# A change to a kernel

A Trainium2 kernel in raw Bass. Each change is traced through the code before it is run; then its result is given, and at the end why.

## The inputs

From the reference program:

~~~python
D_MODEL = 1024
BATCH = 1
SEQ = 512
DEPTH = 2
GRID_W = 64
CTX_LEN = 256
EPS = 1e-6
F32 = jnp.float32
N_EVEN = (DEPTH + 1) // 2
N_ODD = DEPTH // 2
SSD_HEADS = 16
SSD_HEAD_DIM = 64
SSD_INNER = SSD_HEADS * SSD_HEAD_DIM
SSD_GROUPS = 2
SSD_R = SSD_HEADS // SSD_GROUPS
SSD_STATE = 128
SSD_BC = SSD_GROUPS * SSD_STATE
SSD_CHUNK = 128
DT_MIN = 1e-3
DT_MAX = 1e-1
MLSTM_HEADS = 4
MLSTM_QK_DIM = 128
MLSTM_V_DIM = 256
MLSTM_QK = MLSTM_HEADS * MLSTM_QK_DIM
MLSTM_INNER = MLSTM_HEADS * MLSTM_V_DIM
MLSTM_CHUNK = 128
CONV_K = 3
CONV_CH = SSD_INNER + 2 * SSD_BC + 2 * MLSTM_QK
CONV_SPLITS = (SSD_INNER, SSD_BC, SSD_BC, MLSTM_QK, MLSTM_QK)
EVEN_SPLITS = (CONV_CH, SSD_INNER, MLSTM_INNER, MLSTM_INNER, 2 * SSD_HEADS, 2 * MLSTM_HEADS, 2 * MLSTM_HEADS)
EVEN_PROJ = sum(EVEN_SPLITS)
EVEN_MIX = SSD_INNER + MLSTM_INNER
ATT_HEAD_DIM = 64
SWA_HEADS = 8
SWA_KV_HEADS = 2
DENSE_HEADS = 8
DENSE_KV_HEADS = 2
WINDOW = 128
BLOCK = 128
ROPE_THETA = 10000.0
N_GROUPS = 4
~~~

The reference program's inputs, by name, type and shape:

~~~text
x: float32 [1, 512, 1024]
c: float32 [1, 1024]
ctx: float32 [1, 256, 1024]
c_ctx: float32 [1024]
ada_w: float32 [2, 1024, 6144]
ada_b: float32 [2, 6144]
norm1_w: float32 [2, 1024]
norm2_w: float32 [2, 1024]
ev_w_in: float32 [1, 1024, 5680]
ev_conv_w: float32 [1, 3, 2560]
ev_conv_b: float32 [1, 2560]
ev_dt_bias: float32 [1, 2, 16]
ev_a_log: float32 [1, 2, 16]
ev_d_skip: float32 [1, 16]
ev_ssd_norm_w: float32 [1, 1024]
ev_ig_bias: float32 [1, 2, 4]
ev_fg_bias: float32 [1, 2, 4]
ev_mlstm_norm_w: float32 [1, 1024]
ev_w_out: float32 [1, 2048, 1024]
od_w_in: float32 [1, 1024, 1536]
od_sink: float32 [1, 8]
od_q_norm_w: float32 [1, 64]
od_k_norm_w: float32 [1, 64]
od_w_out: float32 [1, 1024, 1024]
moe_w_group: float32 [2, 1024, 4]
moe_w_expert: float32 [2, 1024, 16]
moe_w_gate: float32 [2, 4, 4, 1024, 256]
moe_w_up: float32 [2, 4, 4, 1024, 256]
moe_w_down: float32 [2, 4, 4, 256, 1024]
final_norm_w: float32 [1024]
~~~

## The kernel

This version passes the check below. Parts that the changes do not touch are left out, as marked.

~~~python
from contextlib import ExitStack
import numpy as np
import concourse.bass as bass
from concourse import mybir
from concourse.alu_op_type import AluOpType as ALU
F32 = mybir.dt.float32
BF16 = mybir.dt.bfloat16
I32 = mybir.dt.int32
ACT = mybir.ActivationFunctionType
AX = mybir.AxisListType
P = 128
D = 1024
KD = D // P
# ... lines 14 to 19 left out
BANK = 512
SSD_HEADS, SSD_P, SSD_GROUPS, SSD_STATE = 16, 64, 2, 128
ML_HEADS, ML_QK, ML_V = 4, 128, 256
# ... lines 23 to 47 left out
def load_router(kit, sp, layer):
    for cols, name in ((slice(0, 4), "moe_w_group"), (slice(4, 20), "moe_w_expert")):
        sp.dma_start(kit.wr[:, :, cols], kit.A[name][layer].rearrange("(k p) n -> p k n", p=P)).then_inc(kit.wr_loaded, 16)
class Kit:
# ... lines 52 to 54 left out
        self.consts = self.keep("consts", [P, NCONST])
# ... lines 56 to 64 left out
    def retire(self, prefix, kept=()):
        done = [s for n, s in zip(self.names, self.sems) if n.startswith(prefix) and s not in kept]
        left = [(n, s) for n, s in zip(self.names, self.sems) if s not in done]
        self.names, self.sems = [n for n, _s in left], [s for _n, s in left]
        self.nc.clear_and_free_semaphores(done)
    def dram(self, name, shape, dt=F32):
        return self.nc.dram_tensor(name, shape, dt).ap()
    def keep(self, name, shape, dt=F32):
        return self.stack.enter_context(self.nc.sbuf_tensor(name, shape, dt))
def phase_front(kit):
    nc, A, consts, aT = kit.nc, kit.A, kit.consts, kit.aT
    with ExitStack() as st:
        sb = lambda n, s, d=F32: st.enter_context(nc.sbuf_tensor(f"fr_{n}", s, d))
        ps = lambda n, s: st.enter_context(nc.psum_tensor(f"fr_{n}", s, F32))
# ... lines 79 to 87 left out
        S = lambda n: kit.sem("fr_" + n)
# ... lines 89 to 116 left out
        def _(act):
# ... lines 118 to 137 left out
            def normalise(T):
# ... lines 139 to 141 left out
                nc.scalar.activation(xn[:, T, :], x[:, T, :], ACT.Copy, scale=rs[:, T:T + 1]).then_inc(xn_act, 1)
            def take(T):
                act.wait_ge(x_turned, T + 1)
                nc.scalar.copy(aT[:, 0:KD // 2, T * P:(T + 1) * P], ps_x[T % 2][:, 0:KD // 2, :]).then_inc(act_out, 1)
# ... lines 146 to 155 left out
        def _(dve):
# ... lines 157 to 160 left out
            def square(T):
# ... lines 162 to 166 left out
                V.tensor_reduce(ss[:, T:T + 1], junk2[:, :], AX.X, ALU.add).then_inc(ss_dve, 1)
# ... lines 168 to 226 left out
        last = nc.tensor.matmul(out[32 * j:32 * j + 32, :], ccol[:, k, :], w[:, j * BANK:(j + 1) * BANK],
                                start=(k == 0), stop=(k == KD - 1))
# ... lines 229 to 260 left out
    kit.w_tail = scope.enter_context(kit.nc.sbuf_tensor("ie_w_tail", [P, KD, TAILW], F32))
    kit.mixed = scope.enter_context(kit.nc.sbuf_tensor("ie_mixed", [P, 3 * KH * TH], F32))
    high = kit.room[:, GATE_COLS * TOK:]
    kit.w_conv = [high[:, h * KD * 2 * P:(h + 1) * KD * 2 * P].rearrange("p (k n) -> p k n", k=KD) for h in range(2)]
    kit.ada_acc1 = high[:, 2 * KD * 2 * P:2 * KD * 2 * P + ADA_W]
    kit.tail_clear, kit.tail_loaded = kit.sem("ie_tail_clear"), kit.sem("ie_tail_loaded")
    kit.w_loaded = [kit.sem(f"ie_w_loaded{h}") for h in range(2)]
# ... lines 268 to 275 left out
    kit.clear_first, kit.load_first = clear_first, load_first
def phase_in_even(kit):
    nc, A, consts, aT, pcol = kit.nc, kit.A, kit.consts, kit.aT, kit.pcol
# ... lines 279 to 294 left out
    with ExitStack() as st:
        sb = lambda n, s, d=F32: st.enter_context(nc.sbuf_tensor(f"ie_{n}", s, d))
# ... lines 297 to 334 left out
        S = lambda n: kit.sem("ie_" + n)
# ... lines 336 to 353 left out
        kit.z_stored = z_stored = [S(f"z_stored{s}") for s in range(4)]
        kit.z_all = 16 * ZBLOCKS
# ... lines 356 to 487 left out
        def _(sp):
            small = [(sc["bias"][:, :], A["ev_dt_bias"].rearrange("a d h -> (a d h)")), (sc["alog"][:, :], A["ev_a_log"].rearrange("a d h -> (a d h)")),
# ... lines 490 to 495 left out
            for q in range(2, PAIRS):
# ... lines 497 to 499 left out
                for s in range(4):
                    sp.dma_start(y_rows[:, at[i - 1]:at[i], 4 * h + s, :], zeros.unsqueeze(1).to_broadcast([P, at[i] - at[i - 1], BANK // 4])).then_inc(y_cleared, 16)
# ... lines 502 to 736 left out
        def _(act):
            def soft(n0, n1, asked):
# ... lines 739 to 741 left out
                for dst, src, func, scale in steps[n0:n1]:
                    nc.scalar.activation(dst[:, :], src[:, :], func, scale=scale).then_inc(act_gave, 1)
            for k in BY_ACT:
                for cond, a, b in ((1, 0, CTX), (0, CTX, TOK)):
                    scale, bias = scale_of(cond, k)
                    last = nc.scalar.activation(aT[:, k, a:b], aT[:, k, a:b], ACT.Identity, scale=scale, bias=bias)
                last.then_inc(aT_act, 1)
            def x1(q):
# ... lines 750 to 762 left out
                nc.scalar.copy(dst, region(q, 0)).then_inc(x1_taken, 1)
# ... lines 764 to 822 left out
        def _(dve):
# ... lines 824 to 826 left out
            for k in range(KD):
                if k not in BY_ACT:
                    for cond, a, b in ((1, 0, CTX), (0, CTX, TOK)):
                        scale, bias = scale_of(cond, k)
# ... lines 831 to 992 left out
    after = kit.room5[:, 2 * (NT + 1) * D:RING * SLOT]
    kit.room, kit.beside = after[:, 0:20 * TOK], after[:, 20 * TOK:20 * TOK + 2 * BANK]
# ... lines 995 to 1003 left out
    kit.rc_tiles = {n: [] for n, _shape in shapes}
# ... lines 1005 to 1007 left out
    kit.rc_loaded = {n: [kit.sem(f"rc_{n}_loaded{d}") for d in range(2)] for n in kit.rc_tiles}
# ... lines 1009 to 1018 left out
def phase_recurrent(kit):
    nc, consts = kit.nc, kit.consts
    HD, MV = SSD_HEADS * SSD_P, ML_HEADS * ML_V
# ... lines 1022 to 1030 left out
    with ExitStack() as st:
        sb = lambda n, s: st.enter_context(nc.sbuf_tensor(f"rc_{n}", s, F32))
        two = lambda n, s: [sb(f"{n}{d}", s) for d in range(2)]
        ps = lambda n, s: st.enter_context(nc.psum_tensor(f"rc_{n}", s, F32))
# ... lines 1035 to 1042 left out
        ps_a, ps_n, ps_s = ps("ps_a", [P, HD]), ps("ps_n", [P, ML_HEADS, BANK]), ps("ps_s", [P, 2 * BANK])
        across = lambda a, n: ps_s[:, a:a + n * P].rearrange("p (g l) -> p g l", l=P)
        qk, cb, cbm = across(0, ML_HEADS), across(BANK, SSD_GROUPS), across(BANK + SSD_GROUPS * P, SSD_GROUPS)
        S = lambda n: kit.sem("rc_" + n)
# ... lines 1047 to 1055 left out
        y_last, kit.wr_loaded = S("y_last"), S("wr_loaded")
        first_skip, first_gated, first_squared, first_mean, first_root = (
            S(n) for n in ("first_skip", "first_gated", "first_squared", "first_mean", "first_root"))
        kit.first_loaded = first_loaded = S("first_loaded")
# ... lines 1060 to 1113 left out
        def _(pool):
# ... lines 1115 to 1158 left out
            def add_skip():
                heads = kit.xs[:, :].rearrange("p (h x) -> p h x", x=SSD_P)
                pool.wait_ge(first_loaded, 64)
                G.tensor_tensor(heads, heads, kit.dsk[:, :].unsqueeze(2).to_broadcast([P, SSD_HEADS, SSD_P]), ALU.mult).then_inc(first_skip, 1)
# ... lines 1163 to 1184 left out
        def _(act):
            ACTV = nc.scalar.activation
            ACTV(neg[:, :, :], kit.tokM[:, :, 0:NML], ACT.Copy, scale=-1.0).then_inc(neg_ready, 1)
            def decays_m(n):
# ... lines 1189 to 1196 left out
                ACTV(pt[d][:, :, :], pt[d][:, :, :], ACT.Exp, scale=-1.0).then_inc(pexp_ready, 1)
# ... lines 1198 to 1203 left out
            def decays_s(n):
                d = n % 2
                act.wait_ge(relu_done, 2 * n + 2)
                ACTV(mt[d][:, :, :], mt[d][:, :, :], ACT.Exp, scale=-1.0).then_inc(exp_ready, 1)
# ... lines 1208 to 1308 left out
        def _(dve):
# ... lines 1310 to 1312 left out
            def mask_scores(n):
# ... lines 1314 to 1316 left out
                TT(cbm, cb, mask.unsqueeze(1).to_broadcast([P, SSD_GROUPS, P]), ALU.mult).then_inc(cbm_ready, 1)
                STT(qk, qk, float(ML_QK) ** -0.5, mask.unsqueeze(1).to_broadcast([P, ML_HEADS, P]), ALU.mult, ALU.mult).then_inc(cbm_ready, 1)
# ... lines 1319 to 1330 left out
            def take_yoff(n):
# ... lines 1332 to 1335 left out
                TT(heads(y_place(n)), heads(ps_a[:, :]), kit.tokS[:, T, 64 + 16 * d:80 + 16 * d].unsqueeze(2).to_broadcast([P, SSD_HEADS, SSD_P]),
                   ALU.mult).then_inc(yoff_taken, 1)
            def invert(n):
                d, T = STEPS[n]
                dve.wait_ge(num_ready, n + 1)
                TT(den[d][:, :], ps_n[:, :, ML_V], kit.tokM[:, T, 96 + 4 * d:100 + 4 * d], ALU.max).then_inc(den_ready, 1)
# ... lines 1342 to 1410 left out
def phase_out(kit, layer, sources, w_out, K, h_out):
    nc, A, consts = kit.nc, kit.A, kit.consts
    even = layer == 0
# ... lines 1414 to 1418 left out
    count = len(tiles)
    PIECE = 2
    begin_weights(kit, layer)
    with ExitStack() as st:
        sb = lambda n, s, d=F32: st.enter_context(nc.sbuf_tensor(f"po{layer}_{n}", s, d))
        ps = lambda n, s: st.enter_context(nc.psum_tensor(f"po{layer}_{n}", s, F32))
        w = kit.room5[:, 2 * (NT + 1) * D:RING * SLOT].rearrange("p (k d) -> p k d", d=D) if even else None
# ... lines 1426 to 1428 left out
        yT = [sb(f"yT{j}", [P, K, P]) for j in range(2)] if even else None
        n1 = sb("n1", [P, D])
        tT = kit.yacc[:, NT, :].rearrange("p (k q) -> p k q", q=P) if even else sb("tT", [P, KD, P])
        junk = sb("junk", [P, D])
        junk2 = kit.hacc[:, NT, :] if even else junk
        ss, rs = sb("ss", [P, 8]), sb("rs", [P, 8])
        s2, r2 = sb("s2", [P, 2]), sb("r2", [P, count])
        wr, wr_loaded = kit.wr, kit.wr_loaded
# ... lines 1437 to 1446 stand in the diff
        ps_y = ps("ps_y", [P, D])
        ps_r = ps("ps_r", [P, BANK])
        S = lambda n: kit.sem(f"po{layer}_" + n)
        w_loaded, w_act, w_dve = [S(f"w_loaded{q}") for q in range(K // PIECE)], S("w_act"), S("w_dve")
        gate_loaded, mod_loaded, s2_ready = ([S(f"{n}{s}") for s in range(len(sources))] for n in ("gate_loaded", "mod_loaded", "s2_ready"))
        in_loaded, in_free, h_loaded = S("in_loaded"), S("in_free"), [S(f"h_loaded{j}") for j in range(2)]
        skip_ready, yg_ready, squared, ss_ready, rs_half, rs_ready, mix_ready = (
            S(n) for n in ("skip_ready", "yg_ready", "squared", "ss_ready", "rs_half", "rs_ready", "mix_ready"))
        turned, yT_act, yT_dve, y_ready, gated, h_ready, sq_ready, r2_half, r2_ready, tm_ready, t_ready = (
            S(n) for n in ("turned", "yT_act", "yT_dve", "y_ready", "gated", "h_ready", "sq_ready", "r2_half", "r2_ready", "tm_ready", "t_ready"))
# ... lines 1457 to 1462 stand in the diff
        block = st.enter_context(nc.Block(no_gpsimd_drain=True))
        def rows_here(eng, n):
# ... lines 1465 to 1471 left out
        def _(sp):
            if even:
                w_view = w_out.rearrange("(k p) n -> p k n", p=P)
            def load_in(n):
                T = tiles[n][3]
                rows_T = slice(T * P, (T + 1) * P)
                if even:
# ... lines 1479 to 1489 left out
            def early_rows(n):
                sp.wait_ge(t_stored[n % 2], n // 2 * 16 + 16)
                load_early(kit, sp, layer, n)
            if even:
# ... lines 1494 to 1496 left out
            for n in range(1, count):
                if n + 1 < count:
                    load_in(n + 1)
                load_h(n)
                if not even:
                    for piece in range(3 * (n - 1), 3 * n):
                        load_early(kit, sp, layer, piece)
                elif n >= 2:
                    early_rows(n - 2)
            if even:
                early_rows(count - 2)
        @block.gpsimd
        def _(pool):
# ... lines 1510 to 1517 left out
            def load_table():
                if even:
# ... lines 1520 to 1523 left out
            def prepare(n):
                rows_here(pool, n)
                G.tensor_tensor(xs[:, :].rearrange("p (h x) -> p h x", x=SSD_P), xs[:, :].rearrange("p (h x) -> p h x", x=SSD_P),
                                dsk[:, :].unsqueeze(2).to_broadcast([P, SSD_HEADS, SSD_P]), ALU.mult).then_inc(skip_ready, 1)
                pool.wait_ge(skip_ready, n * 2 - 1)
                G.tensor_tensor(yrow(n), yrow(n), xs[:, :], ALU.add).then_inc(skip_ready, 1)
            def store(n):
# ... lines 1531 to 1534 left out
                if n >= 2:
                    pool.wait_ge(t_stored[n % 2], n // 2 * 16)
                pool.dma_start(kit.t[rows_T, :], yrow(n)).then_inc(t_stored[n % 2], 16)
            if even:
                prepare(1)
            load_table()
            for done in (("ie_", "rc_") if even else ("io_", "at_")):
                kit.retire(done, (kit.wr_loaded, kit.first_loaded))
            for n in range(count):
                if even and n + 2 < count:
                    prepare(n + 2)
                store(n)
            if even:
                pool.wait_ge(tab_loaded, 32)
            for j in range(2):
                pool.wait_ge(h_stored[j], 16 * (count // 2))
        @block.scalar
        def _(act):
# ... lines 1553 to 1571 left out
            def take_turned(n):
                act.wait_ge(turned, n + 1)
                nc.scalar.copy(yT[n % 2][:, 0:K // 2, :], ps_t[:, 0:K // 2, :]).then_inc(yT_act, 1)
# ... lines 1575 to 1582 stand in the diff
                    act.wait_ge(sq_ready, n)
                ACTV(junk2[:, :], h[n % 2][:, :], ACT.Square, accum_out=s2[:, 0:1]).then_inc(sq_ready, 1)
            def root(n):
                act.wait_ge(r2_half, n + 1)
                nc.scalar.sqrt(r2[:, n:n + 1], s2[:, 1:2]).then_inc(r2_ready, 1)
            if even:
                take_turned(0)
                for k in range(K // 2):
                    if k % PIECE == 0:
                        act.wait_ge(w_loaded[k // PIECE], 16)
                    ACTV(w[:, k, :], w[:, k, :], ACT.Copy, scale=kit.pcol[:, COL_SSD + k:COL_SSD + k + 1]).then_inc(w_act, 1)
                prepare(1)
# ... lines 1595 to 1610 stand in the diff
            TT, TS, STT = V.tensor_tensor, V.tensor_scalar, V.scalar_tensor_tensor
            ch = Chain(dve, chain_v)
            def prepare(n):
# ... lines 1614 to 1617 left out
                scale(n, ss)
            def scale(n, sums):
# ... lines 1620 to 1632 left out
            def take_turned(n):
                dve.wait_ge(turned, n + 1)
                V.tensor_copy(yT[n % 2][:, K // 2:K, :], ps_t[:, K // 2:K, :]).then_inc(yT_dve, 1)
# ... lines 1636 to 1648 left out
            def norm(n):
                s = tiles[n][2]
                if n == 0 or tiles[n - 1][2] != s:
                    dve.wait_ge(mod_loaded[s], 48 if s == 0 else 32)
                    STT(sc2[s][:, :], sc2[s][:, :], 1.0, w2[:, :], ALU.add, ALU.mult).then_inc(s2_ready[s], 1)
                dve.wait_ge(sq_ready, n + 1)
                ch(TS(s2[:, 0:1], s2[:, 0:1], 1.0 / D, EPS, ALU.mult, ALU.add))
                V.reciprocal(s2[:, 1:2], s2[:, 0:1]).then_inc(r2_half, 1)
                dve.wait_ge(r2_ready, n + 1)
                dve.wait_ge(s2_ready[s], 1)
                STT(n1[:, :], h[n % 2][:, :], r2[:, n:n + 1], sc2[s][:, :], ALU.mult, ALU.mult).then_inc(tm_ready, 1)
                dve.wait_ge(tm_ready, n + 1)
                TT(yrow(n).rearrange("p (k q) -> p k q", q=P), n1[:, :].rearrange("p (q k) -> p k q", q=P),
                   sh2[s][:, :].rearrange("p (q k) -> p k q", q=P), ALU.add).then_inc(t_ready, 1)
            def fold_router():
                dve.wait_ge(cols_turned, 1)
# ... lines 1665 to 1676 stand in the diff
                ch(V.tensor_copy(shift[:, :, :].rearrange("p s n -> p (s n)"), ps_r[:, BANK - 20 * len(sources):BANK]))
                dve.sem_inc(cols_out, 1)
            def take_logits(n):
                s = tiles[n][2]
                dve.wait_ge(logits_done, n + 1)
                dve.wait_ge(r2_ready, n + 1)
                STT(kit.logits[:, n, :], ps_r[:, 0:20], r2[:, n:n + 1], shift[:, s, :], ALU.mult, ALU.add).then_inc(logits_out, 1)
            if even:
# ... lines 1685 to 1692 left out
            for n in range(count):
                if even and n + 1 < count:
                    take_turned(n + 1)
# ... lines 1696 to 1716 stand in the diff
        def _(pe):
            def turn(n):
                pe.wait_ge(mix_ready, n + 1)
                if n >= 3:
                    pe.wait_ge(tT_ready, n - 2)
                for k in range(K):
                    rows = yrow(n) if k < KD else hrow(n)
                    last = nc.tensor.transpose(ps_t[:, k, :], rows[:, k % KD * P:(k % KD + 1) * P], consts[:, 0:P])
                last.then_inc(turned, 1)
            def product(n, c):
                if even and c == 0:
# ... lines 1728 to 1731 left out
                for k in range(K):
                    if n == 0 and c == 0:
                        pe.wait_ge(kit.ow_loaded[k], 32)
                    last = nc.tensor.matmul(ps_y[:, c * BANK:(c + 1) * BANK], yT[n % 2][:, k, :] if even else kit.oT[:, k, n * P:(n + 1) * P], (w[:, k] if even else kit.ow[k])[:, c * BANK:(c + 1) * BANK],
# ... lines 1736 to 1750 left out
            def turn_t(n):
                pe.wait_ge(h_ready, 2 * n + 2)
                if even and n + 1 < count:
                    pe.wait_ge(yT_act, min(n + 3, count))
                    pe.wait_ge(yT_dve, min(n + 3, count))
                elif n and n + 1 < count:
                    pe.wait_ge(tT_ready, n)
                for k in range(KD):
                    last = nc.tensor.transpose(ps_t[:, KD + k, :], h[n % 2][:, k * P:(k + 1) * P], consts[:, 0:P])
                last.then_inc(t_turned, 1)
            def turn_columns():
                pe.wait_ge(cols_loaded, 16 * NV)
                nc.tensor.transpose(ps_r[:, 32:32 + NV * KD], vec[:, :], consts[0:NV * KD, 0:NV * KD]).then_inc(cols_turned, 1)
            def sum_shift():
                pe.wait_ge(part_ready, 1)
                nc.tensor.matmul(ps_r[:, BANK - 20 * len(sources):BANK], consts[:, C_ONE:C_ONE + P], part[:, :, :].rearrange("p s n -> p (s n)"),
                                 start=True, stop=True).then_inc(part_summed, 1)
            def logits(n):
                pe.wait_ge(tT_ready, n + 1)
                s = tiles[n][2]
                pe.wait_ge(wrs_ready, s + 1)
# ... lines 1772 to 1786 stand in the diff
                        sum_shift()
                    product(n, 1)
# ... lines 1789 to 1792 left out
                elif n and n + 1 < count:
                    product(n, 0)
                    if n == 2:
                        sum_shift()
# ... lines 1797 to 1806 stand in the diff
                    turn(1)
                else:
# ... lines 1809 to 1818 stand in the diff
LANES = P // LANE
RING = 5
MAXGEN = 16
class Places:
    def __init__(self, tiles, fixed, strips, order, ring):
        self.fixed, self.strips, self.order = fixed, strips, order
        self.items = [q for q in order for _ in range(strips[q])]
        assert len(strips) == NEXP and len(self.items) % LANES == 0 and sorted(order) == [q for q in range(NEXP) if strips[q]]
        self.passes = len(self.items) // LANES
        self.first = {q: self.items.index(q) // LANES for q in order}
        self.last = {q: (len(self.items) - 1 - self.items[::-1].index(q)) // LANES for q in order}
        self.base = [LANE * self.items.index(q) if strips[q] else 0 for q in range(NEXP)]
# ... lines 1831 to 1835 left out
        self.before = {q: turns[i - RING] if i >= RING else None for i, q in enumerate(turns)}
# ... lines 1837 to 1841 left out
        rows, price, most = tiles * P * 2, sorted(LANE * n + 1 for n in strips), 0
# ... lines 1843 to 1846 left out
        rest, others = tiles * P * 2 - LANE * sum(strips[:fixed]), NEXP - fixed
        assert rest > others * LANE * strips[fixed] and set(self.items[0:LANES]) == {0}
# ... lines 1849 to 1859 left out
def host_route():
# ... lines 1861 to 1867 left out
    for layer, places in enumerate(PLACES):
# ... lines 1869 to 1871 left out
        r[:, at + 2 * NEXP:at + 3 * NEXP] = [LANE * n for n in places.strips]
    return r
def route_stage(kit, layer, tile0, N, st, ps_one, ps_two):
    nc, consts = kit.nc, kit.consts
    NQ, NE = 2 * N, NCK + 1
    places = PLACES[layer]
    sb = lambda n, s, d=F32: st.enter_context(nc.sbuf_tensor(f"rt{layer}_{n}", s, d))
# ... lines 1879 to 1881 left out
    prod = sb("prod", [P, N, 4, 4])
    full = [sb(f"full{a}", [P, N, NEXP]) for a in range(2)]
    slots = sb("slots", [P, N, NEXP])
    both = sb("both", [P, N, NEXP], BF16)
# ... lines 1886 to 1894 left out
    kit.late_hot = late_hot
# ... lines 1896 to 1902 left out
    S = lambda n: kit.sem(f"rt{layer}_" + n)
    exp_asked, exp_given, chosen, counted, spread, placed, given, listed = (
        S(n) for n in ("exp_asked", "exp_given", "chosen", "counted", "spread", "placed", "given", "listed"))
# ... lines 1906 to 1908 left out
        S(n) for n in ("ids0_ready", "hot0_ready", "first_listed", "first_ready", "planned", "weighed"))
    kit.planned, kit.weighed = planned, weighed
    def sync(sp):
        for tiles_stored in kit.t_stored:
            sp.wait_ge(tiles_stored, 16 * (N // 2))
        for piece in range(EARLY[layer], 3 * places.fixed):
            load_early(kit, sp, layer, piece)
# ... lines 1916 to 1929 left out
    def gpsimd(pool):
# ... lines 1931 to 1933 left out
        for tiles_stored in kit.t_stored:
# ... lines 1935 to 1938 left out
        G.tensor_tensor(ids[:, :, 1, :], past[:, :, :], tab[:, R_TILE + 2 * tile0:R_TILE + 2 * tile0 + NQ].unsqueeze(2).to_broadcast([P, NQ, NE]), ALU.mult).then_inc(given, 1)
# ... lines 1940 to 1946 left out
    def scalar_late(act):
        act.wait_ge(spread, 1)
        nc.scalar.activation(ids[:, :, 0, :], past[:, :, :], ACT.Copy, scale=tab[:, R_PART:R_PART + 1]).then_inc(given_act, 1)
# ... lines 1950 to 1972 left out
    def vector(dve):
        V = nc.vector
        TT, TS, STT, RED = V.tensor_tensor, V.tensor_scalar, V.scalar_tensor_tensor, V.tensor_reduce
# ... lines 1976 to 2007 left out
        TT(hot0[:, :, :], tab[:, R_ROW:R_ROW + P].unsqueeze(1).to_broadcast([P, N, P]), key0[:, :].unsqueeze(2).to_broadcast([P, N, P]), ALU.is_equal).then_inc(hot0_ready, 1)
# ... lines 2009 to 2045 left out
        TT(row_hot[:, :, :], tab[:, R_ROW:R_ROW + P].unsqueeze(1).to_broadcast([P, NQ, P]), row[:, :].unsqueeze(2).to_broadcast([P, NQ, P]), ALU.is_equal).then_inc(placed, 1)
        ch(TT(cmp[:, :, :], tab[:, R_NUM:R_NUM + MAXGEN].unsqueeze(2).to_broadcast([P, MAXGEN, NEXP]),
              end[:, :].unsqueeze(1).to_broadcast([P, MAXGEN, NEXP]), ALU.is_ge))
        ch(RED(cexp[:, :], cmp[:, :, :], AX.X, ALU.add))
# ... lines 2050 to 2068 left out
    def weigh(dve):
        V = nc.vector
        TT, TS, RED = V.tensor_tensor, V.tensor_scalar, V.tensor_reduce
        ch = kit.route_chain
        dve.wait_ge(exp_given, 2)
        ch(RED(pg[:, :, 0], ex[:, :, :], AX.X, ALU.add))
# ... lines 2075 to 2079 left out
        ch(TT(hot, tab[:, R_ROW:R_ROW + P].unsqueeze(1).to_broadcast([P, 2 * LATE, P]),
              within[:, :, :].rearrange("p t a -> p (t a)").unsqueeze(2).to_broadcast([P, 2 * LATE, P]), ALU.is_equal))
        ch(TT(hot, hot, kit.wts[:, 0:LATE, :].rearrange("p t a -> p (t a)").unsqueeze(2).to_broadcast([P, 2 * LATE, P]), ALU.mult))
# ... lines 2083 to 2087 left out
def begin_weights(kit, layer):
    A = kit.A
    GU = 2 * KD * FF
    kit.wgu = [kit.slot[s][:, 0:GU].rearrange("p (c k f) -> p c k f", c=2, k=KD) for s in range(RING)]
    kit.wd = [kit.slot[s][:, GU:GU + FF // P * D].rearrange("p (k d) -> p k d", d=D) for s in range(RING)]
    kit.wgu_loaded, kit.wd_loaded = ([kit.sem(f"ex{layer}_{n}{j}") for j in range(RING)] for n in ("wgu_loaded", "wd_loaded"))
    kit.w_views = [A[n][layer].rearrange("g e (p k) f -> (g e) p k f", p=P) for n in ("moe_w_gate", "moe_w_up", "moe_w_down")]
# ... lines 2095 to 2101 left out
    kit.load_c, kit.load_gu, kit.load_d = load_c, load_gu, load_d
def load_early(kit, sp, layer, piece):
    q, c = piece // 3, piece % 3
# ... lines 2105 to 2110 left out
    kit.xg = [scope.enter_context(nc.sbuf_tensor(f"ex{layer}_xg{j}", [P, D], F32)) for j in range(2)]
    kit.x_loaded = [kit.sem(f"ex{layer}_x_loaded{j}") for j in range(2)]
# ... lines 2113 to 2115 left out
    kit.gather_pass = gather_pass
def phase_experts(kit, layer, tile0, N):
    nc, A, consts = kit.nc, kit.A, kit.consts
# ... lines 2119 to 2125 left out
    with ExitStack() as st:
        sb = lambda n, s, d=F32: st.enter_context(nc.sbuf_tensor(f"ex{layer}_{n}", s, d))
        ps = lambda n, s: st.enter_context(nc.psum_tensor(f"ex{layer}_{n}", s, F32))
# ... lines 2129 to 2134 left out
        ps_gu = [ps(f"ps_gu{j}", [P, 2, FF]) for j in range(2)]
        ps_h, ps_x, ps_d = ps("ps_h", [P, 2, FF]), ps("ps_x", [P, KD, P]), ps("ps_d", [P, D])
        S = lambda n: kit.sem(f"ex{layer}_" + n)
        passed, whole_free = S("passed"), S("whole_free")
        late_turned, late_taken = S("late_turned"), S("late_taken")
        kit.late_summed = late_summed = S("late_summed")
# ... lines 2141 to 2148 left out
        kit.late_sum = late_sum
# ... lines 2150 to 2180 left out
        def _(pool):
# ... lines 2182 to 2191 left out
                                        in_offset=bass.IndirectOffsetOnAxis(ap=idx[:, 0:1], axis=0)).then_inc(x_loaded[WB], 16)
            pool.wait_ge(kit.planned, 2)
            pool.wait_ge(y_stored[LB], held[LB] * 16)
# ... lines 2195 to 2200 stand in the diff
                    kit.gather_final(pool, t)
        @block.tensor
        def _(pe):
# ... lines 2204 to 2310 left out
        def _(act):
            def take_x(c, s, whole=False):
                act.wait_ge(x_turned, c + 1)
                half = KD if whole else KD // 2
                nc.scalar.copy(xT[s][:, 0:half, :], ps_x[:, 0:half, :]).then_inc(xT_act, 1)
# ... lines 2316 to 2318 left out
            def give(c, s, stored, at=None):
                act.wait_ge(d_ready, c + 1)
                if layer == 0:
                    if stored is not None:
                        act.wait_ge(y_stored[s], stored)
                    nc.scalar.copy(y[s][:, 0:BANK], ps_d[:, 0:BANK]).then_inc(y_act, 1)
# ... lines 2325 to 2344 left out
            nc.scalar.copy(late_w[:, :, :].rearrange("p t q -> p (t q)"), ps_late[:, 0:LATE * P]).then_inc(late_taken, 1)
            if layer == 0:
                act.wait_ge(kit.cy_loaded[0], 32)
                act.wait_ge(kit.weighed, 2)
                nc.scalar.activation(kit.cya[0][:, :], kit.cya[0][:, :], ACT.Copy, scale=kit.wts[:, 0, 0:1]).then_inc(late_taken, 1)
# ... lines 2350 to 2416 left out
    sb = lambda n, s: scope.enter_context(nc.sbuf_tensor(f"fn_{n}", s, F32))
    kit.fx, kit.fgate, kit.fw = sb("x", [P, NT - CT, D]), sb("gate", [P, D]), sb("w", [P, D])
    over = kit.room5[:, 2 * SLOT:4 * SLOT].rearrange("p (a t d) -> p a t d", a=3, d=D)
    kit.fya, kit.fyb, kit.fxn = over[:, 0, :, :], over[:, 1, :, :], over[:, 2, :, :]
    kit.fx_loaded, kit.frow_loaded = kit.sem("fn_x_loaded"), kit.sem("fn_row_loaded")
    kit.fya_loaded, kit.fyb_loaded = ([kit.sem(f"fn_{n}{t}") for t in range(NT - CT)] for n in ("ya_loaded", "yb_loaded"))
# ... lines 2423 to 2431 left out
    kit.load_final_row, kit.load_final, kit.gather_final = load_first, load_rows, gather_rows
def last_stage(kit, st):
    nc = kit.nc
    N = NT - CT
    x, fw = kit.fx, kit.fw
    sb = lambda n, s: st.enter_context(nc.sbuf_tensor(f"fn_{n}", s, F32))
    ya, yb, xn = kit.fya, kit.fyb, kit.fxn
    junk, ss, rs = sb("junk", [P, D]), sb("ss", [P, N]), sb("rs", [P, N])
    S = lambda n: kit.sem("fn_" + n)
    ya_loaded, yb_loaded = kit.fya_loaded, kit.fyb_loaded
    summed, h_ready, squared, mean_ready, rs_ready, xn_ready, stored, warm = (
        S(n) for n in ("summed", "h_ready", "squared", "mean_ready", "rs_ready", "xn_ready", "stored", "warm"))
    kit.late_added = h_ready
# ... lines 2445 to 2467 left out
    def vector(dve):
        V = nc.vector
        TT, TS, STT = V.tensor_tensor, V.tensor_scalar, V.scalar_tensor_tensor
# ... lines 2471 to 2474 left out
        def norm(t):
            dve.wait_ge(squared, t + 1)
            TS(ss[:, t:t + 1], ss[:, t:t + 1], 1.0 / D, EPS, ALU.mult, ALU.add).then_inc(mean_ready, 1)
            dve.wait_ge(mean_ready, 2 * t + 1)
            V.reciprocal(ss[:, t:t + 1], ss[:, t:t + 1]).then_inc(mean_ready, 1)
            dve.wait_ge(rs_ready, t + 1)
            STT(xn[:, t, :], x[:, t, :], rs[:, t:t + 1], fw[:, :], ALU.mult, ALU.mult).then_inc(xn_ready, 1)
# ... lines 2482 to 2493 left out
    kit.final = {"scalar": scalar, "add": add, "vector": vector, "sync": sync}
HD, HEADS, KVH = 64, 8, 2
# ... lines 2496 to 2509 left out
    sb = lambda n, s: scope.enter_context(nc.sbuf_tensor(f"io_{n}", s, F32))
    kit.od_w = kit.room5[:, 2 * SLOT:4 * SLOT].rearrange("p (k n) -> p k n", n=QKV)
    kit.odd_slots = (2, 3)
    kit.wn_row, kit.rope = sb("wn_row", [P, 2, HD]), sb("rope", [P, NT - CT, NROPE])
    kit.cya, kit.cyb = [sb("ya0", [P, D])], [sb("yb0", [P, D])]
    kit.cx, kit.cgate = [sb(f"x{j}", [P, D]) for j in range(3)], [sb(f"gate{s}", [P, D]) for s in range(2)]
    S = lambda n: kit.sem("io_" + n)
    kit.od_loaded, kit.small_loaded, kit.gate_loaded = [S(f"od_loaded{c}") for c in range(3)], S("small_loaded"), S("gate_loaded")
# ... lines 2518 to 2541 left out
def phase_in_odd(kit):
# ... lines 2543 to 2545 left out
    with ExitStack() as st:
        sb = lambda n, s, d=F32: st.enter_context(nc.sbuf_tensor(f"io_{n}", s, d))
        ps = lambda n, s: st.enter_context(nc.psum_tensor(f"io_{n}", s, F32))
# ... lines 2549 to 2590 left out
        def _(pool):
# ... lines 2592 to 2600 left out
            for j, heads in enumerate((slice(0, HEADS), slice(HEADS, NR))):
                nc.gpsimd.tensor_copy(wn[:, heads, :], wn_row[:, j, :].unsqueeze(1).to_broadcast([P, heads.stop - heads.start, HD])).then_inc(wn_ready, 1)
# ... lines 2603 to 2673 left out
        def _(act):
            ACTV = nc.scalar.activation
            def scale_first(n):
                j = n % RING
                act.wait_ge(y_loaded[j], n // RING * 32 + 32)
                ACTV(ya[j][:, :], ya[j][:, :], ACT.Copy, scale=kit.wts[:, n, 0:1]).then_inc(first_scaled, 1)
            def norm(n):
                j = n % RING
                if n == 0:
                    act.sem_inc(first_scaled, 1)
                elif n != 1:
                    scale_first(n)
                act.wait_ge(h_ready, n + 1)
                if n:
                    act.wait_ge(sq_ready, n)
                ACTV(junk[:, :], x[j][:, :], ACT.Square, accum_out=css[:, j, 0:1]).then_inc(sq_ready, 1)
                act.wait_ge(rc_half, n + 1)
                nc.scalar.sqrt(crs[:, j:j + 1], css[:, j, 1:2]).then_inc(rc_ready, 1)
                act.wait_ge(rc_ready, n + 1)
                ACTV(xn[j][:, :], x[j][:, :], ACT.Copy, scale=crs[:, j:j + 1]).then_inc(xn_ready, 1)
# ... lines 2694 to 2704 left out
            for T in range(NT):
# ... lines 2706 to 2710 left out
                nc.scalar.copy(proj[:, T, :].rearrange("p (a n) -> p a n", a=2)[:, :, 512:768], ps_kv(T)[:, :].rearrange("p (a n) -> p a n", a=2)).then_inc(taken[KV], 1)
                if T >= CT:
                    act.wait_ge(done[QS], T - CT + 1)
                    nc.scalar.copy(proj[:, T, 0:512], ps_w[QS][:, :]).then_inc(taken[QS], 1)
                if CT <= T < NT - 1:
                    take_x(T + 1)
                if T >= CT:
                    act.wait_ge(done[QD], T - CT + 1)
                    nc.scalar.copy(proj[:, T, HALF_W:HALF_W + 512], ps_w[QD][:, :]).then_inc(taken[QD], 1)
# ... lines 2720 to 2722 left out
                if T > CT:
                    act.wait_ge(q_turned, T - CT)
                    nc.scalar.copy(qT[:, T - 1 - CT, :, :], ps_q[:, :, :]).then_inc(q_taken, 1)
            act.wait_ge(q_turned, NT - CT)
            nc.scalar.copy(qT[:, NT - 1 - CT, :, :], ps_q[:, :, :]).then_inc(q_taken, 1)
        @block.vector
        def _(dve):
# ... lines 2730 to 2733 left out
            def norm(n):
                j, s = n % RING, 0 if n < CT else 1
                if n == 0:
                    dve.sem_inc(summed, 2)
                    dve.sem_inc(h_ready, 1)
                else:
                    dve.wait_ge(y_loaded[j], n // RING * 32 + 32)
                    dve.wait_ge(first_scaled, n + 1)
                    STT(ya[j][:, :], yb[j][:, :], kit.wts[:, n, 1:2], ya[j][:, :], ALU.mult, ALU.add).then_inc(summed, 1)
                    dve.wait_ge(summed, n * 2 + 1)
                    TT(ya[j][:, :], ya[j][:, :], gate[s][:, :], ALU.mult).then_inc(summed, 1)
                    dve.wait_ge(summed, n * 2 + 2)
                    dve.wait_ge(x_loaded[j], n // RING * 16 + 16)
                    TT(x[j][:, :], x[j][:, :], ya[j][:, :], ALU.add).then_inc(h_ready, 1)
                dve.wait_ge(sq_ready, n + 1)
                ch(TS(css[:, j, 0:1], css[:, j, 0:1], 1.0 / D, EPS, ALU.mult, ALU.add))
                V.reciprocal(css[:, j, 1:2], css[:, j, 0:1]).then_inc(rc_half, 1)
# ... lines 2751 to 2812 left out
def phase_attention(kit):
# ... lines 2814 to 2825 left out
    with ExitStack() as st:
        sb = lambda n, s, d=F32: st.enter_context(nc.sbuf_tensor(f"at_{n}", s, d))
        ps = lambda n, s: st.enter_context(nc.psum_tensor(f"at_{n}", s, F32))
# ... lines 2829 to 2835 left out
        ps_s = [ps(f"ps_s{u}", [P, 2 * BANK]) for u in range(2)]
        ps_t = [ps(f"ps_t{b}", [P, BANK]) for b in range(3)]
# ... lines 2838 to 2869 left out
        def _(pool):
# ... lines 2871 to 2879 left out
            G.tensor_copy(sel[:, :, :, :], consts[0:8, 0:8].rearrange("k (u j) -> k j u", j=4).unsqueeze(3).to_broadcast([8, 4, 2, HD])).then_inc(sel_ready, 1)
# ... lines 2881 to 2963 left out
        def _(act):
# ... lines 2965 to 2979 left out
            def copy(g):
                i, kind, j = GROUPS[g]
                tiles = halves(i, kind)[0]
                for u in range(2):
                    what = ("t", g, u, 0)
                    act.wait_ge(t_ready, place[what] + 1)
                    nc.scalar.copy(pT[g // 4 % 2][u][:, 0:len(tiles), j, :], ps_t[place[what] % 3][:, 0:len(tiles) * P].rearrange("p (t q) -> p t q", q=P)).then_inc(t_act, 1)
            def take_spread(b):
# ... lines 2988 to 2991 left out
                nc.scalar.copy(rec_b[:, :], ps_t[place[what] % 3][:, :]).then_inc(t_act, 1)
# ... lines 2993 to 3002 left out
        def _(dve):
# ... lines 3004 to 3028 left out
            def copy(g, u):
                i, kind, j = GROUPS[g]
                tiles = halves(i, kind)[1]
                what = ("t", g, u, 1)
                dve.wait_ge(t_ready, place[what] + 1)
                V.tensor_copy(pT[g // 4 % 2][u][:, tiles[0]:tiles[-1] + 1, j, :], ps_t[place[what] % 3][:, 0:len(tiles) * P].rearrange("p (t q) -> p t q", q=P)).then_inc(t_dve, 1)
# ... lines 3035 to 3040 left out
            def take_rec(b):
                what = ("rec", b)
                dve.wait_ge(t_ready, place[what] + 1)
                V.tensor_copy(rec_t[:, :], ps_t[place[what] % 3][0:8, 0:P]).then_inc(t_dve, 1)
# ... lines 3045 to 3069 left out
def program(nc, A, out):
    with ExitStack() as stack:
# ... lines 3072 to 3085 left out
        def hold(scope, name, shape):
            return scope.enter_context(nc.sbuf_tensor(name, shape, F32))
# ... lines 3088 to 3132 left out
def kernel(**inputs):
# ... lines 3134 to 3140 left out
    for name in _INS + list(tables):
        a = tables[name] if name in tables else _np.ascontiguousarray(inputs[name])
        arrays[f"in_{name}_dram"] = a
        A[name] = nc.dram_tensor(f"in_{name}_dram", a.shape, _mybir.dt.from_np(a.dtype), kind="ExternalInput").ap()
# ... lines 3145 to 3148 left out
~~~

## The check

Each version is built for the chip and then run in the instruction-level simulator with its race detector on. The run must end, and the outputs must be finite and agree with the reference within bounds. A version can fail by a data race, a semaphore race, a deadlock, NaN or inf, wrong values, a read of memory that it has not written, or a refusal by the build. The simulator fills memory that was never written with NaN and refuses most reads of bytes that still belong to an earlier tile.

## Change 1, to the kernel above

~~~diff
--- before.py
+++ after.py
@@ -1437,10 +1437,13 @@
         NV = 1 + 2 * len(sources)
         NSRC = len(sources)
         vec = kit.tokS[0:NV * KD, 0, :] if even else sb("vec", [NV * KD, P])
-        small = kit.tokM[:, :, :].rearrange("p t c -> p (t c)") if even else sb("small", [P, 5 * P])
+        small = kit.tokM[:, :, :].rearrange("p t c -> p (t c)") if even else sb("small", [P, 6 * P])
         piece = lambda a, *shape: small[:, a:a + int(np.prod(shape))].rearrange("p (a b) -> p a b", b=shape[1])
         vcol, part, shift = piece(0, NV, KD), piece(40, NSRC, 20), piece(80, NSRC, 20)
-        prod, wrs = piece(120, KD, 20), [piece(280 + 160 * s, KD, 20) for s in range(NSRC)]
+        wrs = [piece(120 + 32 * KD * s, KD, 32) for s in range(NSRC)]
+        prod = kit.tokS[:, 1:3, :].rearrange("p t c -> p (t c)")[:, 0:KD * 20].rearrange("p (k n) -> p k n", n=20) if even else piece(376, KD, 20)
+        strips = kit.tokS[:, 3, :] if even else small[:, 536:536 + P]
+        fold = kit.tokS[:, 4, 0:20] if even else small[:, 664:684]
         if even:
             xs, zo, dsk = kit.xs, kit.zo, kit.dsk
         ps_t = ps("ps_t", [P, 2 * KD, P])
@@ -1457,6 +1460,7 @@
         h_stored, t_stored = ([S(f"{n}{j}") for j in range(2)] for n in ("h_stored", "t_stored"))
         kit.t_stored = t_stored
         t_turned, tT_ready, logits_done, logits_out = S("t_turned"), S("tT_ready"), S("logits_done"), S("logits_out")
+        strips_done, strips_out = S("strips_done"), S("strips_out")
         chain_v = S("chain_v")
         cols_loaded, cols_turned, cols_out, part_ready, part_summed, wrs_ready, tab_loaded = (
             S(n) for n in ("cols_loaded", "cols_turned", "cols_out", "part_ready", "part_summed", "wrs_ready", "tab_loaded"))
@@ -1575,8 +1579,13 @@
             def take_t(n):
                 act.wait_ge(t_turned, n + 1)
                 if n:
+                    act.wait_ge(strips_done, n)
+                nc.scalar.copy(tT[:, :, :], ps_t[:, KD:2 * KD, :]).then_inc(tT_ready, 1)
+            def take_strips(n):
+                act.wait_ge(strips_done, n + 1)
+                if n:
                     act.wait_ge(logits_done, n)
-                nc.scalar.copy(tT[:, :, :], ps_t[:, KD:2 * KD, :]).then_inc(tT_ready, 1)
+                nc.scalar.copy(strips, ps_r[:, P:2 * P]).then_inc(strips_out, 1)
             def square(n):
                 act.wait_ge(h_ready, 2 * n + 2)
                 if n:
@@ -1595,16 +1604,22 @@
             for n in range(count):
                 if even and n >= 2:
                     take_t(n - 2)
+                if even and n > 2:
+                    take_strips(n - 2)
                 if even and n + 1 < count:
                     take_turned(n + 1)
                 if even and n + 2 < count:
                     prepare(n + 2)
+                if even and n == 2:
+                    take_strips(0)
                 if n and (not even or n + 1 == count):
                     take_t(n - 1)
+                    take_strips(n - 1)
                 square(n)
                 if n + 1 == count:
                     take_t(n)
                 root(n)
+            take_strips(count - 1)
         @block.vector
         def _(dve):
             V = nc.vector
@@ -1665,12 +1680,14 @@
                 ch(V.tensor_copy(vcol[:, :, :].rearrange("p v k -> p (v k)"), ps_r[:, 32:32 + NV * KD]))
                 dve.sem_inc(cols_out, 1)
                 dve.wait_ge(wr_loaded, 32)
+                V.tensor_reduce(fold, consts[:, 0:P].rearrange("p (j n) -> p n j", n=32)[:, 0:20, :], AX.X, ALU.add)
                 for s in range(len(sources)):
                     scale, add = vcol[:, 1 + 2 * s, :], vcol[:, 2 + 2 * s, :]
                     ch(STT(scale, scale, 1.0, vcol[:, 0, :], ALU.add, ALU.mult))
                     ch(TT(prod[:, :, :], wr[:, :, :], add.unsqueeze(2).to_broadcast([P, KD, 20]), ALU.mult))
                     ch(V.tensor_reduce(part[:, s, :], prod[:, :, :].rearrange("p k n -> p n k"), AX.X, ALU.add))
-                    TT(wrs[s][:, :, :], wr[:, :, :], scale.unsqueeze(2).to_broadcast([P, KD, 20]), ALU.mult).then_inc(wrs_ready, 1)
+                    V.memset(wrs[s][:, :, 20:32], 0.0)
+                    TT(wrs[s][:, :, 0:20], wr[:, :, :], scale.unsqueeze(2).to_broadcast([P, KD, 20]), ALU.mult).then_inc(wrs_ready, 1)
                 dve.sem_inc(part_ready, 1)
             def take_shift():
                 dve.wait_ge(part_summed, 1)
@@ -1696,21 +1713,21 @@
                 gates(n, 0)
                 if n == (2 if even else 1):
                     take_shift()
-                if even and n >= 3:
+                if not even and n >= 2:
                     take_logits(n - 2)
                 if even and n + 2 < count:
                     prepare(n + 2)
                 if even and n == 1:
                     fold_router()
                 gates(n, 1)
+                if even and n >= 3:
+                    take_logits(n - 2)
+                if not even and n == 0:
+                    fold_router()
+                norm(n)
                 if even and n == 2:
                     take_logits(0)
                 if n + 1 == count:
-                    take_logits(n - 1)
-                if not even and n == 0:
-                    fold_router()
-                norm(n)
-                if not even and 0 < n < count - 1:
                     take_logits(n - 1)
             take_logits(count - 1)
         @block.tensor
@@ -1772,15 +1789,24 @@
                 if n == 0:
                     pe.wait_ge(cols_out, 2)
                 else:
+                    pe.wait_ge(strips_out, n)
+                    pe.wait_ge(logits_out, n - 1)
+                for k in range(KD):
+                    j = k % 4
+                    last = nc.tensor.matmul(ps_r[32 * j:32 * j + 32, P:2 * P], wrs[s][:, k, :], tT[:, k, :], start=(k < 4), stop=(k >= 4))
+                last.then_inc(strips_done, 1)
+            def fold_logits(n):
+                pe.wait_ge(strips_out, n + 1)
+                if n:
                     pe.wait_ge(logits_out, n)
-                for k in range(KD):
-                    last = nc.tensor.matmul(ps_r[:, 0:20], tT[:, k, :], wrs[s][:, k, :], start=(k == 0), stop=(k == KD - 1))
-                last.then_inc(logits_done, 1)
+                nc.tensor.matmul(ps_r[:, 0:20], strips, fold, start=True, stop=True).then_inc(logits_done, 1)
             if even:
                 turn(0)
             for n in range(count):
                 if not even:
                     product(n, 0)
+                    if n >= 2:
+                        fold_logits(n - 2)
                     if n:
                         turn_t(n - 1)
                     if n == 1:
@@ -1797,10 +1823,14 @@
                     elif n > 2:
                         logits(n - 2)
                     turn(n + 1)
+                    if n > 2:
+                        fold_logits(n - 2)
                     product(n, 1)
                     if n == 2:
                         logits(0)
                     turn_t(n - 1)
+                    if n == 2:
+                        fold_logits(0)
                 elif n == 0:
                     first_product()
                     turn_columns()
@@ -1809,10 +1839,13 @@
                     product(n, 0)
                     logits(n - 2)
                     turn_t(n - 1)
+                    fold_logits(n - 2)
                     product(n, 1)
                     logits(n - 1)
+            fold_logits(count - 2)
             turn_t(count - 1)
             logits(count - 1)
+            fold_logits(count - 1)
 NGRP, EPG, FF = 4, 4, 256
 NEXP = NGRP * EPG
 LANE = 32
@@ -2195,6 +2228,7 @@
             wait_alone(pool, y_stored[WB], n * 16 + held[WB] * 16, passed)
             if layer == 0:
                 kit.gather_odd(pool, 0)
+                kit.retire("po0_", kit.t_stored)
                 pool.wait_ge(y_stored[LB], held[LB] * 16 + 16)
             else:
                 for t in range(NT - CT):
~~~

### Trace

1. The diff, hunk by hunk.
- H1: `small` grows to 6·P (odd); `wrs` becomes [P, KD, 32]; `prod` moves; new SBUF views `strips`, `fold` (in `kit.tokS` when even).
- H2: semaphores `strips_done`, `strips_out`.
- H3: ACT `take_t` waits on `strips_done`; new `take_strips` copies `ps_r[:, 128:256]` to `strips`.
- H4: ACT order of `take_strips`.
- H5: DVE builds `fold`, memsets `wrs[s][:, :, 20:32]`.
- H6: DVE `take_logits` moved.
- H7: PE `logits` writes four 32-partition strips of `ps_r[:, 128:256]`; new `fold_logits` writes `ps_r[:, 0:20]`.
- H8 to H10: `fold_logits` calls in PE order.
- H11: `kit.retire("po0_", kit.t_stored)` on Pool in the layer 0 experts.

2. Layout. With NSRC = 2 (even), `wrs[0]` is `small[120:376]` and `wrs[1]` is 376:632; the old layout reached 280+320 = 600. The width of `tokM` is left out. In the odd layer `prod` is 376:536, `strips` 536:664, `fold` 664:684 of 768. This is disjoint only if NSRC = 1 there; `sources` is left out. In the even layer `vec` is `tokS[:, 0]`, `prod` rows 1 and 2, `strips` row 3, `fold` row 4: disjoint among themselves.

3. Arithmetic. `matmul(ps_r[32j:32j+32, 128:256], wrs[s][:, k, :], tT[:, k, :])` has K = 128, M = 32, N = 128. Quadrant j sums k = j (`start`) and k = j+4 (`stop`). The Trainium skill, "PSUM — Partial Sum Buffer", states that a first matmul clears bits over its bank only in the quadrants it writes, so the four groups stay independent. `fold[p, n]` is the sum over j of `ident[p, 32j+n]`, which is 1 where p mod 32 = n. Then `strips.T @ fold` gives [token, 20] summed over the strips. Rows 20 to 31 of each strip come from memset zeros. The values agree with the old logits.

4. Are `fold` and the memset ordered before PE reads them? Both are DVE instructions issued before the `TT(...).then_inc(wrs_ready, 1)`, with no increment of their own. `logits` waits `wrs_ready >= s + 1`, and several chained DVE instructions lie between `fold` and that `TT`. The memset directly precedes the `TT` and writes other bytes. The DVE queue is strict FIFO; the reader is covered by the later increment on that engine. A small doubt remains here.

5. The new hazard: `ps_r` is [P, 512] fp32, one 2 KiB bank. The same PSUM page warns that any two of TensorE, ScalarE and VectorE on one bank and quadrant collide, even at disjoint columns and even read against read. All logits accesses now cover all 128 partitions:
- PE write L(n) = `logits(n)`, columns 128:256;
- ACT read S(n) = `take_strips(n)`, columns 128:256;
- PE write F(n) = `fold_logits(n)`, columns 0:20;
- DVE read T(n) = `take_logits(n)`, columns 0:20.
Before the change the chain was strict: L(n) waited `logits_out >= n`, so T(n−1) had finished.

6. The chain now. S(n) waits `strips_done >= n+1` (after L(n)) and `logits_done >= n` (after F(n−1)). F(n) waits `strips_out >= n+1` and `logits_out >= n`. T(n) waits `logits_done >= n+1`. L(n) waits `strips_out >= n` and `logits_out >= n - 1`, which means T(n−2) only. Are L(n) and S(n) ordered against T(n−1)? No direct wait does it, so each trip has to be traced for an indirect one.

7. Odd layer, middle trips. PE trip m: `product(m, 0)`, F(m−2), `turn_t(m−1)`, then left-out lines (these hold the in-loop `logits` calls for this layer). DVE trip m: `gates(m, 0)`, T(m−2), `gates(m, 1)`. ACT trip m: `take_t(m−1)`, S(m−1), `square(m)`. S(m−1) needs L(m−1) issued in PE trip m. If L(m−1) follows `product(m, 1)`, nothing printed makes it wait on T(m−2): `tT_ready >= m` comes from `take_t(m−1)`, which follows `turn_t(m−1)` (`h_ready >= 2m`, DVE trip m−1, before T(m−2)). The position of that call is left out, so this stays open.

8. Even layer, middle trips. DVE: trip 2 ends `norm(2)`, T(0); trip 3 has `gates(3,1)`, T(1). PE trip 2 ends L(0), `turn_t(1)`, F(0). PE trip 3: `product(3,0)`, L(1), `turn(4)`, F(1). L(1) waits `tT_ready >= 2`, `strips_out >= 1`, `logits_out >= 0`. `take_t(1)` opens ACT trip 3, after `root(2)`, which waits `r2_half >= 3`; that increment sits inside `norm(2)`, before T(0). `turn_t(1)` waits `yT_dve >= min(4, count)`, given by `take_turned(3)` at the start of DVE trip 2. Both come earlier than T(0). The waits of `product(3,0)` are left out; they would have to name something DVE does after T(0), and the next DVE items are `take_turned(4)` and `gates(3,0)`, the latter a consumer of that product. `yT[1]` for tile 3 came from DVE trip 2. So L(1) and T(0) are unordered by the printed lines.

9. The last trip, with c = count. PE, even: `product(c−1,0)`, L(c−3), `turn_t(c−2)`, F(c−3), `product(c−1,1)`, L(c−2), F(c−2), `turn_t(c−1)`, L(c−1), F(c−1). DVE: `gates(c−1,1)`, T(c−3), `norm(c−1)`, T(c−2), T(c−1). L(c−2) waits `logits_out >= c−3`, so T(c−4); T(c−3) runs after `gates(c−1,1)`, which follows `product(c−1,1)`, just as L(c−2) does. The two start together on bank `ps_r`. L(c−1) waits `logits_out >= c−2`, so T(c−3), and `tT_ready >= c` from `take_t(c−1)`, which follows `square(c−1)` and precedes `root(c−1)`. T(c−2) follows `norm(c−1)`, hence `root(c−1)`, while L(c−1) is released by the copy just before. S(c−1) follows `root(c−1)` and waits only `strips_done >= c`, `logits_done >= c−1`. T(c−2) is unordered with both L(c−1) and S(c−1), in both layers, on fully printed lines.

10. Deadlock? Even ACT: `take_t(0)` in trip 2, S(0) later in trip 2, needing L(0), which follows `product(2,1)`; ACT has already done `take_turned(3)`. `take_t(1)` waits `strips_done >= 1` and `t_turned >= 2`, both from PE trip 2. F(0) waits `strips_out >= 1`, given before `square(2)`. T(0) waits F(0). Trip 3: S(1) waits L(1) and F(0); F(1) waits T(0). Last trip: S(c−3), then `take_t(c−2)`, S(c−2), `square`, `take_t(c−1)`, S(c−1) match the PE order. Every wait names an earlier item, so no cycle shows.

11. Overwrites of `strips` and `tT`. S(n) waits `logits_done >= n`, so F(n−1) has read `strips`. `take_t(n)` waits `strips_done >= n`, so L(n−1) has read `tT`. Both close on those lines.

12. H11. The clear comes in a later phase, keeps `t_stored`, and frees the rest of `po0_`. Routing uses `kit.t_stored` and `rt0_` names. Whether every engine's `po0_` wait is ordered before this Pool clear depends on block boundaries left out; a semaphore race here would come after `phase_out(0)` in any case.

13. Weighing. Values, shapes and counts hold. The wait `logits_out >= n - 1` leaves DVE's read T(n−1) of `ps_r[:, 0:20]` unordered with PE's write and ACT's read of `ps_r[:, 128:256]`, same bank and quadrants, first at L(1) against T(0) in layer 0 and again at the tail. The missing order exists on every schedule and precedes the retire of step 12. The forecast is a PSUM bank conflict reported as a data race.

Verdict before the run: it fails with a data race (chance of passing: 27 in 100).

### Result

The version failed with a data race.

~~~text
PsumBankConflict: PSUM bank conflict (core 0): PE WRITE(po0_ps_r) and the earlier DVE READ(po0_ps_r) both use PSUM bank 6, partitions 0-31, and nothing orders them: the earlier instruction is DVE instruction #652 and engine PE is only synchronized with DVE instructions through #649.
Prior Instruction I-5281 : DVE TensorScalarPtr wait:S[po0_r2_ready_210]>=1 out=[dt.float32@logits_set:[[120, 128], [1, 20]]] in=[dt.float32@po0_ps_r_set:[[512, 128], [1, 20]], dt.float32@po0_r2_set:[[6, 128], [1, 1]], dt.float32@tokM_set+80:[[768, 128], [1, 20]]] op0=AluOpType.mult reverse0=False op1=AluOpType.add reverse1=False apply_transpose=False is_tensor_scalar_addr=False is_scalar_tensor_tensor=True is_tensor_tensor_scan=False negate_second_output=False  update:S[po0_logits_out_220]++1
Current Instruction I-5634 :  PE Matmult wait:S[po0_logits_out_220]>=0 out=[dt.float32@po0_ps_r_set+128:[[512, 32], [1, 128]]] in=[dt.float32@room5_set+12288:[[30720, 128], [1, 128]], dt.float32@tokM_set+120:[[768, 128], [1, 32]]] start_tensor_calc=True stop_tensor_calc=False tile_size=(128, 32) tile_position=(0, 0) 
~~~

## Trying a fix

Step 8 found this fault: I-5634 is L(1), whose `pe.wait_ge(logits_out, n - 1)` became >=0, and DVE #652 is T(0), beyond #649. The repair has to wait for T(n-1); the same line also covers the tail of step 9.

~~~diff
--- before.py
+++ after.py
@@ -1791,5 +1791,5 @@
                 else:
                     pe.wait_ge(strips_out, n)
-                    pe.wait_ge(logits_out, n - 1)
+                    pe.wait_ge(logits_out, n)
                 for k in range(KD):
                     j = k % 4
~~~

Now T(n-1) precedes L(n), and S(n), F(n) and T(n) follow in turn, so every logits access to `ps_r` is ordered. No cycle appears: L(1) needs T(0) from trip 2, L(count-2) needs T(count-3) behind `product(count-1, 1)`, and L(count-1) needs T(count-2), whose F precedes it. The remaining risks are the left-out odd call, which likely stands late in its trip, and a semaphore race at the `po0_` retire that the first fault hid. Chance of passing: 82 in 100.

The patched version passed the check.

The run confirms that ordering `take_logits(n - 1)` before `logits(n)` passes the check; the patched version was not run on a chip. It cures the fault, giving up their overlap. Strips in another PSUM bank would be another place to mend. "`L(count-2)` needs `T(count-3)` behind `product(count-1, 1)`" holds only for the even layer: the odd layer's `take_logits(n - 2)` precedes `gates(n, 1)`. The odd call itself stands in left-out lines, so the printed code shows only that it follows `product(n, 1)`.

## Why change 1 failed

The deciding rule is in the Trainium skill, "PSUM — Partial Sum Buffer": two engines must not use one bank and quadrant at once, even at disjoint columns. Before the change, `pe.wait_ge(logits_out, n)` kept PE behind the DVE read. By that page a chip raises `PSUM_COLLISION` and can return wrong reads whenever the two overlap in time (not run).

The trace in hindsight. Steps 5, 6 and 8 decided it, and they hold. Step 1 miscounts: the diff has ten hunks, so the `fold_logits` calls stand in H7 to H9 and the `retire` is H10. Step 8 rested on the left-out waits of `product(3,0)`; the message shows that they give no order as far as the read. Step 7 left open where the odd layer calls `logits`, though the only left-out lines of that branch (1789 to 1792) follow `product(n, 1)`, which settles it. The message gives `tokM` a row of 768, which holds `wrs[1]` ending at 632 (step 2). The patched version keeps `fold`, the memset and the `retire`, so the checker accepts steps 4 and 12; the chip was not run. The first run stopped before the tail conflicts of step 9; the restored wait orders those too.

To carry over. When a change adds a second use to a PSUM bank, or loosens a wait because the columns are now disjoint, list every engine that touches that bank and quadrant, and find the wait or chain of waits that orders each pair of accesses by different engines on every trip.
